# A change to a kernel

A Trainium2 kernel in raw Bass. Each change is traced through the code before it is run; then its result is given, and at the end why.

## The inputs

From the reference program:

~~~python
D_MODEL = 1024
BATCH = 1
SEQ = 512
DEPTH = 1
DEC_BATCH = 8
DEC_SEQ = 1
PAST_LEN = 4096
PAGE_SIZE = 128
D_RNN = D_MODEL
RG_BLOCKS = 16
RG_BW = D_RNN // RG_BLOCKS
CONV_W = 4
RG_C = 8.0
GLA_HEADS = 4
GLA_DK = D_MODEL // 2
GLA_DV = D_MODEL
GLA_DKH = GLA_DK // GLA_HEADS
GLA_DVH = GLA_DV // GLA_HEADS
GLA_RANK = 16
GLA_TAU = 16.0
GLA_CHUNK = 64
N_GROUPS = 4
EXP_PER_GROUP = 8
N_EXPERTS = N_GROUPS * EXP_PER_GROUP
D_EXPERT = 512
TOP_K = 2
MOE_BLOCK = 128
ALPHA = (2.0 * DEPTH) ** 0.25
BETA = (8.0 * DEPTH) ** -0.25
LN_EPS = 1e-5
RMS_EPS = 1e-6
N_IN = 2 * D_RNN + 2 * GLA_DK + 2 * GLA_DV + GLA_RANK + 2 * D_MODEL
kernel_name = 'hawk_gla_hiermoe_deepnorm_adaln_step'
F32 = jnp.float32
~~~

The reference program's inputs, by name, type and shape:

~~~text
x_prompt: float32 [1, 512, 1024]
x_sample: float32 [8, 1, 1024]
state_conv: float32 [1, 8, 3, 1024]
state_rglru: float32 [1, 8, 1024]
state_gla: float32 [1, 8, 4, 128, 256]
c_prompt: float32 [1, 1024]
c_sample: float32 [8, 1024]
w_mod: float32 [1, 1024, 6144]
b_mod: float32 [1, 6144]
w_in: float32 [1, 1024, 7184]
b_in: float32 [1, 7184]
conv_w: float32 [1, 4, 1024]
conv_b: float32 [1, 1024]
rg_wa: float32 [1, 16, 64, 64]
rg_ba: float32 [1, 1024]
rg_wx: float32 [1, 16, 64, 64]
rg_bx: float32 [1, 1024]
rg_lambda: float32 [1, 1024]
gla_wa2: float32 [1, 16, 512]
gla_ba: float32 [1, 512]
gla_norm_g: float32 [1, 256]
p_a: float32 [1, 1024, 1024]
p_b: float32 [1, 1024, 1024]
w_o: float32 [1, 1024, 1024]
ln1_g: float32 [1, 1024]
ln1_b: float32 [1, 1024]
w_grp: float32 [1, 1024, 4]
b_grp: float32 [1, 4]
w_exp: float32 [1, 1024, 32]
b_exp: float32 [1, 32]
we_gate: float32 [1, 32, 1024, 512]
we_up: float32 [1, 32, 1024, 512]
we_down: float32 [1, 32, 512, 1024]
ln2_g: float32 [1, 1024]
ln2_b: float32 [1, 1024]
~~~

## The kernel

This version passes the check below. Parts that the changes do not touch are left out, as marked.

~~~python
from contextlib import ExitStack
import concourse.bass as bass
from concourse import mybir
F32 = mybir.dt.float32
I32 = mybir.dt.int32
ACT = mybir.ActivationFunctionType
ALU = mybir.AluOpType
AX = mybir.AxisListType.X
P = 128
D = 1024
KD = D // P
T = 512
NS = 8
# ... lines 14 to 19 stand in the diff
DVH = 256
CH = 64
NCH = T // CH
RANK = 16
TAU = 16.0
NG = 4
EPG = 8
NE = NG * EPG
DE = 512
CAP = 64
PAIRS = 2 * NT
NBLK = 48
TW = NBLK + 2
SPLITS = 9
OOB = 1 << 20
ALPHA = 2.0 ** 0.25
LN_EPS = 1e-5
RMS_EPS = 1e-6
BIG = 1e30
WT = KD * 512
# ... lines 40 to 47 left out
R_BIN = 49
R_MISC = 56
ROWS = 57
def plan_jobs():
    jobs = [("pack", 0)] + [("xt", i) for i in range(TILES)]
# ... lines 53 to 66 left out
    jobs += [("ss", 0), ("ss", 1), ("gg", 0), ("ss", 2), ("gg", 1), ("ss", 3)]
    jobs += [("gg", c) for c in range(2, 8)]
    for a, b in (("ga", "pa"), ("gb", "pb")):
# ... lines 70 to 80 stand in the diff
WTILES = ([("w_mod", m * 512) for m in range(12)]
          + [("w_in", c) for c in (0, 1024, 512, 1536, 2048, 2560, 3072, 3584, 4096, 4608)]
          + [("w_in", 5136), ("p_a", 0), ("w_in", 5136 + 512), ("p_a", 512)]
# ... lines 84 to 88 left out
def ring_plan():
    last, turns, plan = {}, {}, []
# ... lines 91 to 96 left out
RING = ring_plan()
def build(nc, t, outs):
    (y_prompt, y_sample, new_conv_p, new_rg_p, new_gla_p, new_conv_s, new_rg_s, new_gla_s) = outs
    hf_dram = nc.dram_tensor("hf_scratch", (NT, D), F32, kind="Internal").ap()
    table_dram = nc.dram_tensor("table_scratch", (CAP * TW, 2), I32, kind="Internal").ap()
    pair_dram = nc.dram_tensor("pair_scratch", (PAIRS, D), F32, kind="Internal").ap()
    with ExitStack() as ctx:
        sem_names = {}
        def sem(name):
            sem_names[name] = ctx.enter_context(nc.semaphore(name))
            return sem_names[name]
        MEM = 53100
        mem = ctx.enter_context(nc.sbuf_tensor("mem", [P, MEM], F32))
        ps = ctx.enter_context(nc.psum_tensor("ps", [P, 8, 512], F32))
        def area(at, *shape):
            n = 1
            for s in shape:
                n *= s
            v = mem[:, at:at + n]
            if len(shape) == 2:
                v = v.rearrange("p (a b) -> p a b", b=shape[1])
            if len(shape) == 3:
                v = v.rearrange("p (a b c) -> p a b c", b=shape[1], c=shape[2])
            return v
        ring = [area(s * WT, KD, 512) for s in range(6)]
        B = 3 * WT
# ... lines 123 to 134 left out
        Z0 = A0 + 8320
# ... lines 136 to 144 left out
        S = [area(Z0, HEADS, DVH), area(Z0 + 1040, HEADS, DVH)]
# ... lines 146 to 148 left out
        sq = [area(TB + 1040 * j, 2, NT) for j in range(2)]
        rms = [area(Z0 + 2080 + NT * j, NT) for j in range(2)]
        gt = [area(Z0 + 3120 + NT * j, NT) for j in range(2)]
        bc = area(A0, 4, D)
        lnp = area(A0 + 4160, 2, D)
        hf = [area(A0 + 4160 + 2048 + 1024 * j, D) for j in range(2)]
        lt = [area(B + 4160 + 1024 * j, D) for j in range(2)]
        hfT = [area(B + 1024 * j, KD, P) for j in range(2)]
        xT = [area(Z0 + 512 * j, KD, CAP) for j in range(2)]
        sg = [area(Z0 + 1024 + 512 * j, DE) for j in range(2)]
        act = [area(Z0 + 2048 + 512 * j, DE) for j in range(2)]
        acT = [area(Z0 + 3072 + 256 * j, 4, CAP) for j in range(2)]
        xg = [area(A0 + 4160 + 1024 * j, D) for j in range(2)]
        yb = [area(A0 + 4160 + 2048 + 1024 * j, D) for j in range(2)]
        ln2 = area(0, 2, D)
        yp = [area(WT + 2048 * i, 2, D) for i in range(TILES)]
        ft = [area(4 * WT + 1024 * j, D) for j in range(TILES)]
        small = [Z0 + 4160]
        def keep(*shape):
            n = 1
            for s in shape:
                n *= s
            v = area(small[0], *shape)
            small[0] += n
            assert small[0] <= MEM, small[0]
            return v
        ident = keep(P)
        ones = keep(P)
        upper = keep(P)
# ... lines 178 to 183 left out
        route_w = keep(KD, NG + NE)
# ... lines 185 to 190 left out
        ela = keep(HEADS, NS)
        dec = keep(HEADS, NCH)
        bt = keep(HEADS, NCH)
# ... lines 194 to 199 stand in the diff
        v_samp = area(2 * WT, D)
        v_samp = keep(D)
        rt = [TB]
        def rtmp(*shape):
            n = 1
            for s in shape:
                n *= s
            v = area(rt[0], *shape)
            rt[0] += n
            assert rt[0] <= TB + 3968
            return v
# ... lines 211 to 216 left out
        g_m = rtmp(12, TILES)
        ml = rtmp(TILES, NE)
        e_eq = rtmp(TILES, NE)
# ... lines 220 to 225 stand in the diff
        many = rtmp(NE, SPLITS)
        prod = rtmp(TILES, 2, NE)
        r1 = rtmp(TILES, 2)
        b1 = rtmp(TILES, 2)
        q1 = rtmp(TILES, 2)
        ge = rtmp(TILES * 2, SPLITS - 1)
        blk_f = rtmp(NBLK)
        iota_i = rtmp(64)
# ... lines 234 to 243 stand in the diff
        oobt = area(2 * WT, TW * 2).bitcast(I32)
        outrow = area(2 * WT + 1024, 2, D)
        job_done = sem("job_done")
# ... lines 247 to 258 left out
        act_step = sem("act_step")
        dve_step = sem("dve_step")
        xn_ready = sem("xn_ready")
        rstd_q = sem("rstd_q")
# ... lines 263 to 310 left out
        hf_ready = sem("hf_ready")
        hf_out = [sem(f"hf_out{j}") for j in range(2)]
        hfT_ready = sem("hfT_ready")
# ... lines 314 to 322 left out
        blocks_ready = sem("blocks_ready")
        pair = lambda name: [sem(f"{name}{j}") for j in range(2)]
        we_in = [sem(f"we_in{s}") for s in range(6)]
# ... lines 326 to 328 left out
        moved = pair("moved")
        xt_done = pair("xt_done")
        xT_ready = pair("xT_ready")
        gu_done = sem("gu_done")
# ... lines 333 to 335 left out
        acT_ready = pair("acT_ready")
        dn_done = sem("dn_done")
        y_ready = pair("y_ready")
        started = sem("started")
# ... lines 340 to 345 stand in the diff
        fin_q = sem("fin_q")
        fin_a = sem("fin_a")
        norm_ready = sem("norm_ready")
        y_out_ready = sem("y_out_ready")
        out_sem = sem("out_sem")
        STARTS_AT_ONE = [s for l in (xt_done, xT_ready, act_ready, tr_done, acT_ready, y_ready)
                         for s in l]
        def rows(i):
            return P if i < 4 else NS
        def slot_banks(job):
            s = 2 * (INDEX[job] % 3)
            return ps[:, s:s + 2, :]
# ... lines 358 to 361 left out
        def await_job(eng, job):
            eng.wait_ge(job_done, INDEX[job] + 1)
# ... lines 364 to 367 left out
        def _(sp):
            sp.dma_start(x_tok[0:NS, 4, :], t["x_sample"].rearrange("b o d -> (b o) d")).then_inc(x_in, 16)
            sp.dma_start(x_tok[:, 0:4, :], t["x_prompt"][0].rearrange("(i p) d -> p i d", p=P)).then_inc(x_in, 16)
            def load_tile(n):
                name, col = WTILES[n]
                s, before, _ = RING[n]
                if before is not None:
                    sp.wait_ge(w_used, before + 1)
# ... lines 376 to 379 left out
            def load_state(b):
                if b >= 2:
                    sp.wait_ge(st_out[b % 2], 16 * (b // 2))
                    sp.wait_ge(job_done, INDEX[("os", b - 2)] + 1)
                else:
                    sp.wait_ge(job_done, INDEX[("kt", 3)] + 1)
# ... lines 386 to 400 left out
            sp.dma_start(new_conv_p[0, 0], outrow[0:3, 0, :]).then_inc(out_sem, 16)
            sp.dma_start(new_conv_s[0, :, 2, :], outrow[3:11, 0, :]).then_inc(out_sem, 16)
# ... lines 403 to 432 stand in the diff
                sp.dma_start(yp[i][0:r], pair_dram[2 * P * i:2 * P * i + 2 * r, :].rearrange("(p k) d -> p k d", k=2))\
                  .then_inc(yp_in[i], 16)
            for v, name in enumerate(("ln2_g", "ln2_b")):
                sp.dma_start(ln2[:, v, :], t[name][0:1, :].to_broadcast([P, D])).then_inc(ln2_in, 16)
            for i in range(TILES):
                sp.wait_ge(y_out_ready, i + 1)
                r = rows(i)
                dst = y_prompt[0][i * P:i * P + r, :] if i < 4 else y_sample.rearrange("b o d -> (b o) d")
                sp.dma_start(dst, ft[i][0:r, :]).then_inc(out_sem, 16)
            sp.wait_ge(out_sem, 16 * (4 + TILES))
            sp.wait_ge(s_out, 16)
            for j in range(2):
                sp.wait_ge(st_out[j], 16 * (NS // 2))
        @block.gpsimd
        def _(pool):
            steps = [0]
            def link(ins):
                steps[0] += 1
                ins.then_inc(pool_step, 1)
                pool.wait_ge(pool_step, steps[0])
# ... lines 453 to 481 left out
            pool.iota(oobt[0:CAP, :], pattern=[[0, TW * 2]], base=OOB, channel_multiplier=0).then_inc(oob_ready, 1)
            pool.wait_ge(oob_ready, 1)
            pool.dma_start(table_dram.rearrange("(p b) c -> p (b c)", p=CAP), oobt[0:CAP, :]).then_inc(table_clear, 16)
# ... lines 485 to 492 left out
            link(pool.iota(ii[:, 0:NBLK], pattern=[[1, NBLK]], base=0, channel_multiplier=0))
            link(pool.tensor_copy(blk_f[:], ii[:, 0:NBLK]))
            for k in range(2):
# ... lines 496 to 501 stand in the diff
            pool.sem_inc(gu_done, 2)
            pool.sem_inc(dn_done, 2)
# ... lines 504 to 506 left out
            for i in range(TILES):
                for k in range(2):
                    pool.indirect_dma_start(
                        table_dram, bass.IndirectOffsetOnAxis(ap=addr_i[0:rows(i), i, k:k + 1], axis=0),
                        payload[0:rows(i), i, k, :], None).then_inc(table_filled, 16)
# ... lines 512 to 515 left out
            for j in range(2):
                h = TW // 2
                pool.dma_start(idx[0:CAP, j * h:j * h + h, :], tv[:, j * h:j * h + h, :]).then_inc(moved[j], 16)
            pool.wait_ge(moved[0], 16)
            pool.wait_ge(moved[1], 16)
            for j in range(2):
                pool.wait_ge(hf_out[j], 16 * (3 - j))
            def gather(j):
                pool.sem_inc(pool_turns, 1)
# ... lines 525 to 527 left out
            for j in range(2):
                pool.tensor_copy(gidx[j][0:CAP, :], idx[0:CAP, j, 0:1]).then_inc(idx_copied, 1)
                pool.wait_ge(idx_copied, j + 1)
                gather(j)
            pool.wait_ge(blocks_ready, 1)
            n = pool.value_load(plan[0:1, N_BLK:N_BLK + 1], min_val=0, max_val=NBLK)
            with pool.Fori(0, NBLK // 2) as i:
                for j in range(2):
                    with pool.If(n > i * 2 + j):
# ... lines 537 to 541 left out
                        pool.wait_ge(moved[j], i * 16 + 16)
# ... lines 543 to 545 left out
                        pool.wait_ge(y_ready[j], i * 2 + 3)
                        pool.sem_inc(pool_turns, 1)
# ... lines 548 to 559 stand in the diff
            def link(ins):
                steps[0] += 1
                ins.then_inc(act_step, 1)
                sc.wait_ge(act_step, steps[0])
# ... lines 564 to 575 left out
            sc.dma_start(mod_sb[0:9, :], t["b_mod"][0:1, :].to_broadcast([9, 6 * D])).then_inc(bmod_in, 16)
            sc.dma_start(alpha_w[:], t["w_in"][0][:, 5120:5136].rearrange("(k p) n -> p k n", p=P)).then_inc(small_in, 16)
            sc.dma_start(route_w[:, :, 0:NG], t["w_grp"][0].rearrange("(k p) n -> p k n", p=P)).then_inc(small_in, 16)
            sc.dma_start(route_w[:, :, NG:NG + NE], t["w_exp"][0].rearrange("(k p) n -> p k n", p=P)).then_inc(small_in, 16)
            sc.dma_start(route_b[:, 0:NG], t["b_grp"][0:1, :].to_broadcast([P, NG])).then_inc(small_in, 16)
            sc.dma_start(route_b[:, NG:NG + NE], t["b_exp"][0:1, :].to_broadcast([P, NE])).then_inc(small_in, 16)
            sc.dma_start(new_conv_s[0, :, 0:2, :], t["state_conv"][0][:, 1:3, :]).then_inc(s_out, 16)
            await_job(sc, ("pack", 0))
# ... lines 584 to 587 left out
            for i in range(TILES + 1):
                if i < TILES:
                    sc.wait_ge(rstd_q, i + 1)
                    sc.activation(mv[0:rows(i), 2:3], mv[0:rows(i), 1:2], ACT.Sqrt).then_inc(rstd_a, 1)
# ... lines 592 to 602 left out
            for k in range(KD):
                sc.activation(hT[:, k, 0:T], hT[:, k, 0:T], ACT.Identity, bias=modT[:, k, 8:9],
                              scale=modT[:, 8 + k, 8:9]).then_inc(hT_act, 1)
# ... lines 606 to 613 left out
            for g in range(2):
                for c in range(4 * g, 4 * g + 4):
                    await_job(sc, ("rx", c))
                    link(sc.activation(halves(A[:, c, :]), two_halves(("rx", c)), ACT.Identity,
                                       bias=fp[:, c, R_BIN:R_BIN + 1]))
# ... lines 619 to 622 left out
                for c in range(4 * g, 4 * g + 4):
                    await_job(sc, ("ry", c))
                    link(sc.activation(halves(O[:, c, :]), two_halves(("ry", c)), ACT.Gelu_apprx_tanh,
                                       bias=fp[:, c, R_BIN + 1:R_BIN + 2]))
# ... lines 627 to 634 left out
                    for name, job, row in (("r", "ra", R_BA), ("i", "ri", R_BX)):
                        await_job(sc, (job, c))
                        link(sc.activation(halves(rg[name][c % 2]), two_halves((job, c)), ACT.Sigmoid,
                                           bias=fp[:, c, row:row + 1]))
# ... lines 639 to 642 left out
            for c in range(8):
                await_job(sc, ("qk", c))
                sc.activation(halves(Q[:, c, :]), two_halves(("qk", c)), ACT.Identity,
                              bias=fp[:, c, R_BIN + 2:R_BIN + 3]).then_inc(freed(("qk", c)), 1)
            await_job(sc, ("al", 0))
            link(sc.activation(halves(al[0:RANK, :]), two_halves(("al", 0))[0:RANK], ACT.Identity,
                               bias=fp[0:RANK, 6, R_MISC:R_MISC + 1]))
# ... lines 650 to 652 left out
            for c in range(HEADS):
                await_job(sc, ("la", c))
                sc.activation(halves(L[:, c, :]), two_halves(("la", c)), ACT.Identity,
                              bias=fp[:, c, R_MISC:R_MISC + 1]).then_inc(freed(("la", c)), 1)
# ... lines 657 to 665 left out
            for c in range(8):
# ... lines 667 to 669 left out
                link(sc.activation(halves(vf[c % 2]), two_halves(("v", c)), ACT.Identity,
                                   bias=fp[:, c, R_BIN + 3:R_BIN + 4]))
# ... lines 672 to 692 left out
            def gate(c):
# ... lines 694 to 696 left out
                link(sc.activation(halves(gt[c % 2]), two_halves(("gg", c)), ACT.Silu,
                                   bias=fp[:, c, R_BIN + 4:R_BIN + 5]))
# ... lines 699 to 701 left out
            sc.wait_ge(freed(("os", 7)), INDEX[("os", 7)] // 3 + 1)
            for j in range(2):
                sc.wait_ge(st_out[j], 16 * (NS // 2))
# ... lines 705 to 719 left out
            for job, dst, row in (("ga", Z, 5), ("gb", Q, 6)):
                for c in range(KD):
                    await_job(sc, (job, c))
                    link(sc.activation(halves(dst[:, c, :]), two_halves((job, c)), ACT.Sigmoid,
                                       bias=fp[:, c, R_BIN + row:R_BIN + row + 1]))
                    sc.sem_inc(freed((job, c)), 1)
                    sc.sem_inc(sig_ready, 1)
            for k, (job, m) in enumerate((("rlT", 11), ("hlT", 9))):
                await_job(sc, (job, 0))
                if k == 0:
                    sc.wait_ge(table_clear, 16)
                link(sc.activation(outrow[0:m, k, :].rearrange("p (h n) -> p h n", h=2), slot_banks((job, 0))[0:m], ACT.Copy))
                sc.sem_inc(freed((job, 0)), 1)
                sc.sem_inc(outs_ready, 1)
# ... lines 734 to 748 stand in the diff
            sc.activation(g_e[:], g_e[:], ACT.Exp).then_inc(ge_a, 1)
            sc.wait_ge(ge_q, 2)
            sc.activation(g_m[:, 6, :], g_m[:, 5, :], ACT.Exp).then_inc(ge_a, 1)
            sc.wait_ge(blocks_ready, 1)
            sc.wait_ge(started, 1)
            sc.wait_ge(xt_done[0], 2)
            sc.activation(xT[0], ps[:, 0, :].rearrange("p (k n) -> p k n", k=KD), ACT.Copy).then_inc(xT_ready[0], 1)
            n = sc.value_load(plan[0:1, N_BLK:N_BLK + 1], min_val=0, max_val=NBLK)
            with sc.Fori(0, NBLK // 2) as i:
                for j in range(2):
                    with sc.If(n > i * 2 + j):
                        sc.wait_ge(gu_done, i * 2 + (j + 3))
                        sc.wait_ge(act_ready[j], i + 1)
                        sc.activation(sg[j][CAP:2 * CAP, :], ps[0:CAP, 2 + j, :], ACT.Silu).then_inc(sg_ready[j], 1)
                        sc.wait_ge(xt_done[1 - j], i + (2 + j))
                        sc.wait_ge(gu_done, i * 2 + (j + 2))
                        sc.activation(xT[1 - j], ps[:, 1 - j, :].rearrange("p (k n) -> p k n", k=KD), ACT.Copy)\
                          .then_inc(xT_ready[1 - j], 1)
                        sc.wait_ge(tr_done[j], i + 2)
# ... lines 768 to 784 stand in the diff
            def link(ins):
                steps[0] += 1
                ins.then_inc(dve_step, 1)
                v.wait_ge(dve_step, steps[0])
            roots = [0]
            def layer_stats(x, r, ask, answer):
                link(v.bn_stats(stats[0:r, 0, :], x[:, 0:512]))
                link(v.bn_stats(stats[0:r, 1, :], x[:, 512:1024]))
                link(v.bn_aggr(mv[0:r, 0:2], stats[0:r].rearrange("p a b -> p (a b)")))
                v.tensor_scalar_add(mv[0:r, 1:2], mv[0:r, 1:2], LN_EPS).then_inc(ask, 1)
                roots[0] += 1
                v.wait_ge(answer, roots[0])
                link(v.reciprocal(mv[0:r, 3:4], mv[0:r, 2:3]))
            def normalise(out, x, r):
                return v.tensor_scalar(out, x, mv[0:r, 0:1], mv[0:r, 3:4], ALU.subtract, ALU.mult)
            v.wait_ge(x_in, 32)
            for i in range(TILES):
                r = rows(i)
                layer_stats(x_tok[0:r, i, :], r, rstd_q, rstd_a)
                if i >= 2:
                    await_job(v, ("xt", i - 2))
# ... lines 806 to 815 left out
            def add_mod(m):
                await_job(v, ("mod", m))
# ... lines 818 to 906 left out
            for n in range(NCH):
# ... lines 908 to 919 left out
                ds = slot_banks(("ds", n)).rearrange("p b (h w) -> p (b h) w", w=DVH)
# ... lines 921 to 927 left out
                v.sem_inc(freed(("ds", n)), 1)
# ... lines 929 to 967 left out
            for c in range(KD):
                v.wait_ge(sig_ready, c + 1)
                await_job(v, ("pa", c))
                link(v.tensor_tensor(halves(Z[:, c, :]), halves(Z[:, c, :]), two_halves(("pa", c)), ALU.mult))
                v.sem_inc(freed(("pa", c)), 1)
            for c in range(KD):
                v.wait_ge(sig_ready, KD + c + 1)
                await_job(v, ("pb", c))
# ... lines 976 to 979 left out
            for k in range(4):
                await_job(v, ("bc", k))
# ... lines 982 to 987 left out
            def add_route_bias(i):
                r = rows(i)
                await_job(v, ("lg", i))
                if i == 4:
                    v.wait_ge(iotas, 1)
# ... lines 993 to 999 stand in the diff
                uh = u.rearrange("p (h n) -> p h n", h=2)
                x = x_tok[0:r, i, :]
                link(v.tensor_tensor(uh, slot_banks(("wo", i))[0:r], modvec(0, i).rearrange("p (h n) -> p h n", h=2), ALU.mult))
                v.sem_inc(freed(("wo", i)), 1)
                link(v.scalar_tensor_tensor(u, x, ALPHA, u, ALU.mult, ALU.add))
                layer_stats(u, r, rstd_q, rstd_a)
                link(normalise(u, u, r))
# ... lines 1007 to 1023 stand in the diff
            bro = lambda a, n: a.unsqueeze(2).to_broadcast([P, TILES, n])
            j4b = j4.unsqueeze(1).to_broadcast([P, TILES, NG])
# ... lines 1026 to 1056 left out
            v.wait_ge(ge_a, 2)
            link(v.tensor_scalar_add(g_m[:, 8, :], g_m[:, 6, :], 1.0))
            link(v.reciprocal(g_m[:, 8, :], g_m[:, 8, :]))
# ... lines 1060 to 1073 stand in the diff
                b = big[0:1, 0:n, :]
                link(v.tensor_tensor(b, values.unsqueeze(1).to_broadcast([1, n, NE]),
                                     limits.unsqueeze(2).to_broadcast([1, n, NE]), ALU.is_le))
# ... lines 1077 to 1104 left out
            one = lambda c, x, y, o1, o2: link(v.tensor_scalar(plan[0:1, c:c + NBLK], pl_i[0:1, 0:NBLK], x, y, o1, o2))
            link(v.tensor_single_scalar(pl_i[0:1, NBLK:2 * NBLK], pl_i[0:1, 0:NBLK], 1, ALU.bitwise_and))
            link(v.tensor_scalar_mul(plan[0:1, BLK_SLOT:BLK_SLOT + NBLK], pl_i[0:1, NBLK:2 * NBLK], 3 * WT))
# ... lines 1108 to 1127 stand in the diff
                v.wait_ge(yw_ready, i + 1)
                y0 = yp[i][0:r, 0, :]
# ... lines 1130 to 1140 stand in the diff
                n = INDEX[job]
                if n >= 3:
                    pe.wait_ge(slot_free[n % 3], n // 3)
                return slot_banks(job)
            def done(ins):
                ins.then_inc(job_done, 1)
# ... lines 1147 to 1322 left out
                done(ins)
            for job, src, m in (("rlT", rl, 11), ("hlT", hl, 9)):
                out = start((job, 0))
# ... lines 1326 to 1348 stand in the diff
                    for k in range(KD):
# ... lines 1350 to 1369 stand in the diff
                    ins = pe.transpose(ps[:, j, k * CAP:(k + 1) * CAP],
                                       xg[j][0:CAP, :].rearrange("s (p k) -> s k p", k=KD)[:, k, :], ident[0:CAP, 0:CAP])
                ins.then_inc(xt_done[j], 1)
            def gate_up(j, slot):
# ... lines 1374 to 1377 left out
                ins.then_inc(gu_done, 1)
            def down(j, slot):
                wd = ring[3 * slot + 2].rearrange("p k n -> p (k n)").rearrange("p (k n) -> p k n", k=4)
                for k in range(4):
                    for q in range(2):
                        ins = pe.matmul(ps[CAP * q:CAP * q + CAP, 4 + j, :], acT[j][:, k, :],
                                        wd[:, k, q * 512:(q + 1) * 512], start=(k == 0), stop=(k == 3))
                ins.then_inc(dn_done, 1)
            pe.wait_ge(started, 1)
            pe.wait_ge(blocks_ready, 1)
# ... lines 1388 to 1401 stand in the diff
                        for slot in range(2):
                            with pe.If(lies < 1 if slot == 0 else lies > 0):
                                gate_up(j, slot)
# ... lines 1405 to 1410 stand in the diff
                        for k in range(4):
                            ins = pe.transpose(ps[:, 6 + j, k * CAP:(k + 1) * CAP],
# ... lines 1413 to 1425 stand in the diff
        "we_down", "ln2_g", "ln2_b"]
_OUTS = [(1, T, D), (NS, 1, D), (1, 1, CONV - 1, D), (1, 1, D), (1, 1, HEADS, DKH, DVH), (1, NS, CONV - 1, D),
         (1, NS, D), (1, NS, HEADS, DKH, DVH)]
# ... lines 1429 to 1442 left out
~~~

## The check

Each version is built for the chip and then run in the instruction-level simulator with its race detector on. The run must end, and the outputs must be finite and agree with the reference within bounds. A version can fail by a data race, a semaphore race, a deadlock, NaN or inf, wrong values, a read of memory that it has not written, or a refusal by the build. The simulator fills memory that was never written with NaN and refuses most reads of bytes that still belong to an earlier tile.

## Change 1, to the kernel above

~~~diff
--- before.py
+++ after.py
@@ -14,6 +14,7 @@
 NT = T + NS
 HALF = NT // 2
 TILES = 5
+ORDER = (4, 0, 1, 2, 3)
 CONV = 4
 HEADS = 4
 DKH = 128
@@ -70,11 +71,11 @@
         for g in range(2):
             jobs += [(a, c) for c in range(4 * g, 4 * g + 4)] + [(b, c) for c in range(4 * g, 4 * g + 4)]
     jobs += [("bc", v) for v in range(4)] + [("rlT", 0), ("hlT", 0)]
-    for i in range(TILES):
-        jobs.append(("wo", i))
-        if i >= 1:
-            jobs += [("ht", i - 1), ("lg", i - 1)]
-    jobs += [("ht", 4), ("lg", 4), ("rk", 0)]
+    for p in range(TILES):
+        jobs.append(("wo", ORDER[p]))
+        if p >= 1:
+            jobs += [("ht", ORDER[p - 1]), ("lg", ORDER[p - 1])]
+    jobs += [("ht", ORDER[4]), ("lg", ORDER[4]), ("rk", 0)]
     return jobs
 JOBS = plan_jobs()
 INDEX = {job: n for n, job in enumerate(JOBS)}
@@ -194,6 +195,7 @@
         stats = keep(2, 6)
         mv = keep(4)
         wpair = keep(TILES, 2)
+        fmv = keep(TILES, 4)
         wa2 = area(2 * WT + 2048, 512)
         al = area(2 * WT + 2560, NT)
         scan_mask = area(2 * WT + 3080, NT)
@@ -220,6 +222,7 @@
         OH = rtmp(TILES, 2, NE)
         M = rtmp(TILES, NE)
         rank = rtmp(TILES, NE)
+        before = rtmp(TILES + 1, NE)
         cnt = rtmp(5, NE)
         pl_f = rtmp(2 * NBLK)
         pl_i = rtmp(2 * NBLK).bitcast(I32)
@@ -234,10 +237,10 @@
         addr_f = rtmp(TILES, 2)
         addr_i = keep(TILES, 2).bitcast(I32)
         payload = keep(TILES, 2, 2).bitcast(I32)
-        plan = area(Z0 + 3720, 3 * NBLK + 2 * NE + 2).bitcast(I32)
+        plan = area(Z0 + 3720, 3 * NBLK + 2 * NE + 4).bitcast(I32)
         BLK_SLOT, BLK_IN0, BLK_IN1 = 0, NBLK, 2 * NBLK
         LD_EXPERT, LD_AFTER = 3 * NBLK, 3 * NBLK + NE
-        N_BLK, N_LD = 3 * NBLK + 2 * NE, 3 * NBLK + 2 * NE + 1
+        N_BLK, N_LD, N_EVEN, N_ODD = (3 * NBLK + 2 * NE + k for k in range(4))
         idx = area(Z0 + 3584, TW, 2).bitcast(I32)
         gidx = [area(Z0 + 3700 + j, 1).bitcast(I32) for j in range(2)]
         sidx = [area(Z0 + 3702 + j, 1).bitcast(I32) for j in range(2)]
@@ -340,6 +343,7 @@
         scattered = sem("scattered")
         pe_turns = sem("pe_turns")
         pool_turns = sem("pool_turns")
+        sp_turns = sem("sp_turns")
         ln2_in = sem("ln2_in")
         yp_in = [sem(f"yp_in{i}") for i in range(TILES)]
         yw_ready = sem("yw_ready")
@@ -403,30 +407,47 @@
             sp.wait_ge(outs_ready, 2)
             sp.dma_start(new_rg_p[0], outrow[0:1, 1, :]).then_inc(out_sem, 16)
             sp.dma_start(new_rg_s[0], outrow[1:9, 1, :]).then_inc(out_sem, 16)
-            for i in range(TILES):
-                sp.wait_ge(hf_ready, i + 1)
-                sp.dma_start(hf_dram[i * P:i * P + rows(i), :], hf[i % 2][0:rows(i), :]).then_inc(hf_out[i % 2], 16)
+            for m in range(3):
+                sp.sem_inc(we_in[3 + m], 16)
+            def load_expert(slot, m, e):
+                w = t[("we_gate", "we_up", "we_down")[m]][0, bass.ds(e, 1) if not isinstance(e, int) else slice(e, e + 1)]
+                to = ring[3 * slot + m]
+                if m < 2:
+                    sp.dma_start(to, w.rearrange("o (p k) n -> p (o k) n", p=P)).then_inc(we_in[3 * slot + m], 16)
+                else:
+                    sp.dma_start(to.rearrange("p k n -> p (k n)"), w.rearrange("o (p k) n -> p (o k n)", p=P))\
+                      .then_inc(we_in[3 * slot + m], 16)
+            def store_hf(p):
+                i = ORDER[p]
+                sp.wait_ge(hf_ready, p + 1)
+                sp.dma_start(hf_dram[i * P:i * P + rows(i), :], hf[p % 2][0:rows(i), :]).then_inc(hf_out[p % 2], 16)
+            sp.wait_ge(out_sem, 16 * 4)
+            load_expert(0, 2, 0)
+            for p in range(4):
+                store_hf(p)
+            sp.wait_ge(job_done, INDEX[("wo", ORDER[4])] + 1)
+            load_expert(0, 0, 0)
+            load_expert(0, 1, 0)
+            load_expert(1, 0, 1)
+            store_hf(4)
+            sp.wait_ge(job_done, INDEX[("lg", ORDER[4])] + 1)
+            load_expert(1, 1, 1)
+            sp.wait_ge(blocks_ready, 1)
+            load_expert(1, 2, 1)
             sp.wait_ge(loads_ready, 1)
             sp.wait_ge(started, 1)
             n = sp.value_load(plan[0:1, N_LD:N_LD + 1], min_val=0, max_val=NE)
-            sp.wait_ge(out_sem, 16 * 4)
-            for m in range(3):
-                sp.sem_inc(we_in[3 + m], 16)
-            with sp.Fori(0, NE // 2) as i:
+            with sp.Fori(1, NE // 2) as i:
                 for j in range(2):
                     with sp.If(n > i * 2 + j):
                         e = sp.value_load(plan[0:1, bass.ds(i * 2 + (j + LD_EXPERT), 1)], min_val=0, max_val=NE - 1)
                         after = sp.value_load(plan[0:1, bass.ds(i * 2 + (j + LD_AFTER), 1)], min_val=0, max_val=NBLK)
-                        sp.wait_ge(gu_done, after + 2)
-                        for s, w in ((0, "we_gate"), (1, "we_up")):
-                            sp.dma_start(ring[3 * j + s], t[w][0, bass.ds(e, 1)].rearrange("o (p k) n -> p (o k) n", p=P))\
-                              .then_inc(we_in[3 * j + s], 16)
-                        sp.wait_ge(dn_done, after + 2)
-                        if j == 1:
-                            sp.wait_ge(blocks_ready, 1)
-                        sp.dma_start(ring[3 * j + 2].rearrange("p k n -> p (k n)"),
-                                     t["we_down"][0, bass.ds(e, 1)].rearrange("o (p k) n -> p (o k n)", p=P))\
-                          .then_inc(we_in[3 * j + 2], 16)
+                        for m in range(3):
+                            if m != 1:
+                                sp.wait_ge(gu_done if m == 0 else dn_done, after + 2)
+                                sp.sem_inc(sp_turns, 1)
+                            sp.wait_ge(we_in[3 * j + m], i * 16 + 16 * j)
+                            load_expert(j, m, e)
             sp.wait_ge(scattered, 1)
             for i in range(TILES):
                 r = rows(i)
@@ -496,6 +517,7 @@
                 link(pool.iota(payload[:, :, k, 0], pattern=[[P, TILES]], base=0, channel_multiplier=1))
                 link(pool.iota(payload[:, :, k, 1], pattern=[[2 * P, TILES]], base=k, channel_multiplier=2))
             link(pool.memset(LG[:, 4, :], 0.0))
+            link(pool.memset(before[:, 0, :], 0.0))
             pool.sem_inc(iotas, 1)
             for s in STARTS_AT_ONE:
                 pool.sem_inc(s, 1)
@@ -548,12 +570,17 @@
                         pool.indirect_dma_start(
                             pair_dram, bass.IndirectOffsetOnAxis(ap=sidx[j][0:CAP, 0:1], axis=0),
                             yb[j][0:CAP, :], None, bounds_check=PAIRS - 1, oob_is_err=False).then_inc(moved[j], 16)
-            with pool.Fori(0, NBLK // 2) as i:
-                for j in range(2):
-                    with pool.If(n > i * 2 + j):
-                        pool.wait_ge(moved[j], i * 16 + 32)
-                        pool.sem_inc(pool_turns, 1)
+            for j, at in ((0, N_EVEN), (1, N_ODD)):
+                m = pool.value_load(plan[0:1, at:at + 1], min_val=0, max_val=NBLK // 2)
+                pool.wait_ge(moved[j], m * 16 + 16)
+                pool.sem_inc(pool_turns, 1)
             pool.sem_inc(scattered, 1)
+            pool.wait_ge(ln2_in, 32)
+            for i in range(TILES):
+                r = rows(i)
+                pool.wait_ge(norm_ready, i + 1)
+                link(pool.tensor_tensor(yp[i][0:r, 1, :], yp[i][0:r, 1, :], ln2[0:r, 0, :], ALU.mult))
+                pool.tensor_tensor(ft[i][0:r, :], yp[i][0:r, 1, :], ln2[0:r, 1, :], ALU.add).then_inc(y_out_ready, 1)
         @block.scalar
         def _(sc):
             steps = [0]
@@ -734,15 +761,15 @@
             sc.wait_ge(z_ready, KD)
             for v, name in enumerate(("ln1_g", "ln1_b")):
                 sc.dma_start(lnp[:, v, :], t[name][0:1, :].to_broadcast([P, D])).then_inc(lnp_in, 16)
-            for i in range(TILES):
+            for p, i in enumerate(ORDER):
                 for k in range(2):
-                    sc.wait_ge(rstd_q, TILES + 2 * i + k + 1)
+                    sc.wait_ge(rstd_q, TILES + 2 * p + k + 1)
                     sc.activation(mv[0:rows(i), 2:3], mv[0:rows(i), 1:2], ACT.Sqrt).then_inc(rstd_a, 1)
                 await_job(sc, ("ht", i))
-                if i >= 2:
-                    await_job(sc, ("lg", i - 2))
+                if p >= 2:
+                    await_job(sc, ("lg", ORDER[p - 2]))
                 v = slot_banks(("ht", i)).rearrange("p h (k n) -> p (h k) n", k=4)[:, :, 0:rows(i)]
-                link(sc.activation(hfT[i % 2][:, :, 0:rows(i)], v, ACT.Copy))
+                link(sc.activation(hfT[p % 2][:, :, 0:rows(i)], v, ACT.Copy))
                 sc.sem_inc(freed(("ht", i)), 1)
                 sc.sem_inc(hfT_ready, 1)
             sc.wait_ge(ge_q, 1)
@@ -768,17 +795,20 @@
                         sc.wait_ge(dn_done, i * 2 + (j + 1))
                         sc.activation(acT[j], ps[:, 6 + j, 0:4 * CAP].rearrange("p (k n) -> p k n", k=4), ACT.Copy)\
                           .then_inc(acT_ready[j], 1)
-                        sc.wait_ge(dn_done, i * 2 + (j + 3))
-                        sc.wait_ge(moved[j], i * 16 + 16)
-                        sc.activation(yb[j][0:CAP, 512:1024], ps[CAP:2 * CAP, 4 + j, :], ACT.Copy).then_inc(y_ready[j], 1)
-            for i in range(TILES):
+            def weigh(i):
                 r = rows(i)
                 sc.wait_ge(yp_in[i], 16)
                 sc.activation(yp[i][0:r, 0, :], yp[i][0:r, 0, :], ACT.Copy, scale=wpair[0:r, i, 0:1]).then_inc(yw_ready, 1)
+            weigh(0)
             for i in range(TILES):
                 r = rows(i)
-                sc.wait_ge(fin_q, i + 1)
-                sc.activation(mv[0:r, 2:3], mv[0:r, 1:2], ACT.Sqrt).then_inc(fin_a, 1)
+                if i + 1 < TILES:
+                    weigh(i + 1)
+                sc.wait_ge(fin_q, 2 * i + 1)
+                sc.activation(fmv[0:r, i, 2:3], fmv[0:r, i, 1:2], ACT.Sqrt).then_inc(fin_a, 1)
+                sc.wait_ge(fin_q, 2 * i + 2)
+                sc.activation(yp[i][0:r, 1, :], yp[i][0:r, 0, :], ACT.Identity, bias=fmv[0:r, i, 2:3],
+                              scale=fmv[0:r, i, 3:4]).then_inc(norm_ready, 1)
         @block.vector
         def _(v):
             steps = [0]
@@ -993,7 +1023,7 @@
                 link(v.tensor_tensor(LG[0:r, i, :], slot_banks(("lg", i))[0:r, 0, 0:NG + NE], route_b[0:r, :], ALU.add))
                 v.sem_inc(freed(("lg", i)), 1)
             v.wait_ge(lnp_in, 32)
-            for i in range(TILES):
+            for p, i in enumerate(ORDER):
                 r = rows(i)
                 await_job(v, ("wo", i))
                 u = lt[0][0:r, :]
@@ -1007,17 +1037,17 @@
                 link(v.tensor_tensor(u, u, lnp[0:r, 0, :], ALU.mult))
                 link(v.tensor_tensor(x, u, lnp[0:r, 1, :], ALU.add))
                 layer_stats(x, r, rstd_q, rstd_a)
-                if i >= 2:
-                    v.wait_ge(hf_out[i % 2], 16 * (i // 2))
-                    await_job(v, ("ht", i - 2))
-                h = hf[i % 2][0:r, :]
+                if p >= 2:
+                    v.wait_ge(hf_out[p % 2], 16 * (p // 2))
+                    await_job(v, ("ht", ORDER[p - 2]))
+                h = hf[p % 2][0:r, :]
                 link(normalise(h, x, r))
                 link(v.tensor_tensor(h, h, modvec(2, i), ALU.mult))
                 link(v.tensor_tensor(h, h, modvec(1, i), ALU.add))
                 v.sem_inc(hf_ready, 1)
-                if i >= 1:
-                    add_route_bias(i - 1)
-            add_route_bias(4)
+                if p >= 1:
+                    add_route_bias(ORDER[p - 1])
+            add_route_bias(ORDER[4])
             v.wait_ge(iotas, 1)
             GL = LG[:, :, 0:NG]
             EL = LG[:, :, NG:NG + NE].rearrange("p t (g e) -> p t g e", g=NG)
@@ -1060,14 +1090,17 @@
             link(v.tensor_tensor(wpair[:, :, 0], g_m[:, 8, :], g_m[:, 2, :], ALU.mult))
             link(v.tensor_tensor(wpair[:, :, 1], wpair[:, :, 0], g_m[:, 6, :], ALU.mult))
             await_job(v, ("rk", 0))
-            rk = slot_banks(("rk", 0))[:, 0, 0:(TILES + 1) * NE].rearrange("p (t e) -> p t e", e=NE)
-            link(v.tensor_copy(rank[:], rk[:, 0:TILES, :]))
-            cb = rk[:, TILES, :].unsqueeze(2).to_broadcast([P, NE, SPLITS])
+            rk = slot_banks(("rk", 0))[:, :, 0:TILES * NE].rearrange("p h (t e) -> p h t e", e=NE)
+            for i in range(TILES):
+                link(v.tensor_tensor(before[:, i + 1, :], before[:, i, :], rk[:, 1, i, :], ALU.add))
+            link(v.tensor_tensor(rank[:], rk[:, 0], before[:, 0:TILES, :], ALU.add))
+            cb = before[:, TILES, :].unsqueeze(2).to_broadcast([P, NE, SPLITS])
             link(v.tensor_tensor(many[:], cb, m64.unsqueeze(1).to_broadcast([P, NE, SPLITS]), ALU.is_gt))
             link(v.tensor_reduce(cnt[:, 0, :], many[:], AX, ALU.add))
             link(v.tensor_tensor_scan(cnt[:, 1, :], ones[:, 0:NE], cnt[:, 0, :], 0.0, ALU.mult, ALU.add))
             link(v.tensor_tensor(cnt[:, 2, :], cnt[:, 1, :], cnt[:, 0, :], ALU.subtract))
             link(v.tensor_scalar_min(cnt[:, 3, :], cnt[:, 0, :], 1.0))
+            link(v.tensor_scalar(cnt[:, 3, 0:2], cnt[:, 0, 0:2], 0.0, 1.0, ALU.mult, ALU.add))
             link(v.tensor_tensor_scan(cnt[:, 4, :], ones[:, 0:NE], cnt[:, 3, :], 0.0, ALU.mult, ALU.add))
             big = area(Z0 + 1024, NBLK, NE)
             def counted(limits, values, weights, n, out):
@@ -1108,20 +1141,33 @@
             for at, plus in ((BLK_IN0, 2), (BLK_IN1, 3)):
                 link(v.tensor_scalar_add(pl_i[0:1, NBLK:2 * NBLK], pl_i[0:1, 0:NBLK], plus))
                 link(v.tensor_single_scalar(plan[0:1, at:at + NBLK], pl_i[0:1, NBLK:2 * NBLK], 1, ALU.logical_shift_right))
+            for at, plus in ((N_EVEN, 1), (N_ODD, 0)):
+                link(v.tensor_scalar_add(pl_i[0:1, 0:1], plan[0:1, N_BLK:N_BLK + 1], plus))
+                link(v.tensor_single_scalar(plan[0:1, at:at + 1], pl_i[0:1, 0:1], 1, ALU.logical_shift_right))
             v.sem_inc(blocks_ready, 1)
             n = v.value_load(plan[0:1, N_BLK:N_BLK + 1], min_val=0, max_val=NBLK)
-            with v.Fori(0, NBLK // 2) as i:
+            def take_result(i, j):
+                v.wait_ge(dn_done, i * 2 + (j + 3))
+                v.wait_ge(moved[j], i * 16 + 16)
+                for q in range(2):
+                    v.tensor_copy(yb[j][0:CAP, q * 512:(q + 1) * 512], ps[CAP * q:CAP * q + CAP, 4 + j, :])\
+                     .then_inc(y_ready[j], 1)
+            def two_blocks(i):
                 for j in range(2):
                     with v.If(n > i * 2 + j):
                         v.wait_ge(sg_ready[j], i + 1)
                         v.wait_ge(tr_done[j], i + 1)
                         v.tensor_tensor(act[j][0:CAP, :], sg[j][CAP:2 * CAP, :], ps[CAP:2 * CAP, 2 + j, :], ALU.mult)\
                          .then_inc(act_ready[j], 1)
-                        v.wait_ge(dn_done, i * 2 + (j + 3))
-                        v.wait_ge(moved[j], i * 16 + 16)
-                        v.tensor_copy(yb[j][0:CAP, 0:512], ps[0:CAP, 4 + j, :]).then_inc(y_ready[j], 1)
-            v.wait_ge(ln2_in, 32)
-            roots[0] = 0
+                    if j == 1:
+                        with v.If(n > i * 2):
+                            take_result(i, 0)
+                    elif not isinstance(i, int):
+                        with v.If(n > i * 2 - 1):
+                            take_result(i - 1, 1)
+            two_blocks(0)
+            with v.Fori(1, NBLK // 2) as i:
+                two_blocks(i)
             for i in range(TILES):
                 r = rows(i)
                 x = x_tok[0:r, i, :]
@@ -1130,11 +1176,15 @@
                 link(v.scalar_tensor_tensor(y0, yp[i][0:r, 1, :], wpair[0:r, i, 1:2], y0, ALU.mult, ALU.add))
                 link(v.tensor_tensor(y0, y0, modvec(3, i), ALU.mult))
                 link(v.scalar_tensor_tensor(y0, x, ALPHA, y0, ALU.mult, ALU.add))
-                layer_stats(y0, r, fin_q, fin_a)
-                link(normalise(y0, y0, r))
-                link(v.tensor_tensor(y0, y0, ln2[0:r, 0, :], ALU.mult))
-                link(v.tensor_tensor(ft[i][0:r, :], y0, ln2[0:r, 1, :], ALU.add))
-                v.sem_inc(y_out_ready, 1)
+                link(v.bn_stats(stats[0:r, 0, :], y0[:, 0:512]))
+                link(v.bn_stats(stats[0:r, 1, :], y0[:, 512:1024]))
+                link(v.bn_aggr(fmv[0:r, i, 0:2], stats[0:r].rearrange("p a b -> p (a b)")))
+                link(v.tensor_scalar_add(fmv[0:r, i, 1:2], fmv[0:r, i, 1:2], LN_EPS))
+                v.sem_inc(fin_q, 1)
+                v.wait_ge(fin_a, i + 1)
+                link(v.reciprocal(fmv[0:r, i, 3:4], fmv[0:r, i, 2:3]))
+                link(v.scalar_tensor_tensor(fmv[0:r, i, 2:3], fmv[0:r, i, 0:1], -1.0, fmv[0:r, i, 3:4], ALU.mult, ALU.mult))
+                v.sem_inc(fin_q, 1)
         @block.tensor
         def _(pe):
             def start(job):
@@ -1326,23 +1376,24 @@
                 for k in range(KD):
                     ins = pe.transpose(out[0:m, k // 4, (k % 4) * P:(k % 4 + 1) * P], src[:, k, :], ident[:])
                 done(ins)
-            def route(i):
+            def route(p):
+                i = ORDER[p]
                 r = rows(i)
-                pe.wait_ge(hf_ready, i + 1)
+                pe.wait_ge(hf_ready, p + 1)
                 out = start(("ht", i))
                 for k in range(KD):
-                    ins = pe.transpose(out[:, k // 4, (k % 4) * P:(k % 4) * P + r], hf[i % 2][0:r, k * P:(k + 1) * P],
+                    ins = pe.transpose(out[:, k // 4, (k % 4) * P:(k % 4) * P + r], hf[p % 2][0:r, k * P:(k + 1) * P],
                                        ident[0:r, 0:r])
                 done(ins)
-                pe.wait_ge(hfT_ready, i + 1)
+                pe.wait_ge(hfT_ready, p + 1)
                 out = start(("lg", i))
                 for k in range(KD):
-                    ins = pe.matmul(out[0:r, 0, 0:NG + NE], hfT[i % 2][:, k, 0:r], route_w[:, k, :],
+                    ins = pe.matmul(out[0:r, 0, 0:NG + NE], hfT[p % 2][:, k, 0:r], route_w[:, k, :],
                                     start=(k == 0), stop=(k == KD - 1))
                 done(ins)
             pe.wait_ge(z_ready, KD)
             wo = [weight_tile(), weight_tile()]
-            for i in range(TILES):
+            for p, i in enumerate(ORDER):
                 r = rows(i)
                 out = start(("wo", i))
                 for h in range(2):
@@ -1350,20 +1401,15 @@
                         ins = pe.matmul(out[0:r, h, :], Z[:, k, i * P:i * P + r], wo[h][:, k, :],
                                         start=(k == 0), stop=(k == KD - 1))
                 done(ins)
-                if i >= 1:
-                    route(i - 1)
+                if p >= 1:
+                    route(p - 1)
             route(4)
             pe.wait_ge(m_ready, 1)
             out = start(("rk", 0))
-            for i in range(TILES + 1):
-                o = out[:, 0, i * NE:(i + 1) * NE]
-                for k in range(min(i, TILES)):
-                    r = rows(k)
-                    pe.matmul(o, ones[0:r, :], M[0:r, k, :], start=(k == 0), stop=(i == TILES and k == TILES - 1))
-                if i < TILES:
-                    r = rows(i)
-                    pe.matmul(o, upper[0:r, :], M[0:r, i, :], start=(i == 0), stop=True)
-            done(pe.matmul(out[:, 0, 480:512], ones[:], M[:, 0, :], start=True, stop=True))
+            for h, w in enumerate((upper, ones)):
+                pe.matmul(out[:, h, 0:4 * NE], w[:], M[:, 0:4, :].rearrange("p t e -> p (t e)"), start=True, stop=True)
+                ins = pe.matmul(out[:, h, 4 * NE:5 * NE], w[0:NS, :], M[0:NS, 4, :], start=True, stop=True)
+            done(ins)
             def transpose_rows(j):
                 pe.sem_inc(pe_turns, 1)
                 for k in range(KD):
@@ -1388,14 +1434,25 @@
             pe.wait_ge(xg_in[0], 16)
             transpose_rows(0)
             n = pe.value_load(plan[0:1, N_BLK:N_BLK + 1], min_val=0, max_val=NBLK)
-            with pe.Fori(0, NBLK // 2) as i:
+            def weights_of(b):
+                return (pe.value_load(plan[0:1, bass.ds(b + BLK_SLOT, 1)], min_val=0, max_val=3 * WT),
+                        pe.value_load(plan[0:1, bass.ds(b + BLK_IN0, 1)], min_val=1, max_val=NE),
+                        pe.value_load(plan[0:1, bass.ds(b + BLK_IN1, 1)], min_val=1, max_val=NE))
+            def finish(i, j):
+                pe.wait_ge(acT_ready[j], i + 2)
+                pe.wait_ge(y_ready[j], i * 2 + 1)
+                lies, in0, in1 = weights_of(i * 2 + j)
+                pe.wait_ge(we_in[2], in0 * 16)
+                pe.wait_ge(we_in[5], in1 * 16)
+                for slot in range(2):
+                    with pe.If(lies < 1 if slot == 0 else lies > 0):
+                        down(j, slot)
+            def two_blocks(i):
                 for j in range(2):
                     with pe.If(n > i * 2 + j):
                         pe.wait_ge(xT_ready[j], i + 2)
                         pe.wait_ge(act_ready[j], i + 1)
-                        lies = pe.value_load(plan[0:1, bass.ds(i * 2 + j + BLK_SLOT, 1)], min_val=0, max_val=3 * WT)
-                        in0 = pe.value_load(plan[0:1, bass.ds(i * 2 + j + BLK_IN0, 1)], min_val=1, max_val=NE)
-                        in1 = pe.value_load(plan[0:1, bass.ds(i * 2 + j + BLK_IN1, 1)], min_val=1, max_val=NE)
+                        lies, in0, in1 = weights_of(i * 2 + j)
                         for m in range(2):
                             pe.wait_ge(we_in[m], in0 * 16)
                             pe.wait_ge(we_in[3 + m], in1 * 16)
@@ -1405,6 +1462,13 @@
                         pe.wait_ge(xg_in[1 - j], i * 16 + 16 * (1 + j))
                         pe.wait_ge(xT_ready[1 - j], i + (1 + j))
                         transpose_rows(1 - j)
+                    if j == 1:
+                        with pe.If(n > i * 2):
+                            finish(i, 0)
+                    elif not isinstance(i, int):
+                        with pe.If(n > i * 2 - 1):
+                            finish(i - 1, 1)
+                    with pe.If(n > i * 2 + j):
                         pe.wait_ge(act_ready[j], i + 2)
                         pe.wait_ge(acT_ready[j], i + 1)
                         pe.sem_inc(pe_turns, 1)
@@ -1413,13 +1477,9 @@
                                                act[j][0:CAP, :].rearrange("s (p k) -> s k p", k=4)[:, k, :],
                                                ident[0:CAP, 0:CAP])
                         ins.then_inc(tr_done[j], 1)
-                        pe.wait_ge(acT_ready[j], i + 2)
-                        pe.wait_ge(y_ready[j], i * 2 + 1)
-                        pe.wait_ge(we_in[2], in0 * 16)
-                        pe.wait_ge(we_in[5], in1 * 16)
-                        for slot in range(2):
-                            with pe.If(lies < 1 if slot == 0 else lies > 0):
-                                down(j, slot)
+            two_blocks(0)
+            with pe.Fori(1, NBLK // 2) as i:
+                two_blocks(i)
 _INS = ["x_prompt", "x_sample", "state_conv", "state_rglru", "state_gla", "c_prompt", "c_sample", "w_mod", "b_mod",
         "w_in", "b_in", "conv_w", "conv_b", "rg_wa", "rg_ba", "rg_wx", "rg_bx", "rg_lambda", "gla_wa2", "gla_ba",
         "gla_norm_g", "p_a", "p_b", "w_o", "ln1_g", "ln1_b", "w_grp", "b_grp", "w_exp", "b_exp", "we_gate", "we_up",
~~~

### Trace

Step 1, the hunks in order.
- `ORDER = (4, 0, 1, 2, 3)` is added, and the `wo`/`ht`/`lg` jobs follow it.
- `fmv` (20 words), `before` (192 words of `rtmp`) and `N_EVEN`, `N_ODD` in `plan` are new; `sp_turns` is a new semaphore.
- SP loads experts 0 and 1 early through `load_expert`, into `ring[0..5]`, between the `store_hf` calls; its dynamic loop starts at 1.
- Pool clears `before`, waits once per parity on `moved`, and does the last scale and add into `ft`.
- ACT follows `ORDER`, loses the `yb` copy, and gains the final normalisation (`norm_ready`).
- DVE follows `ORDER`, sums `before`, forces `cnt[:, 3, 0:2]` to 1, makes both `yb` copies, and is skewed by one block.
- PE follows `ORDER`, rewrites `rk`, and delays `down` by one block.

Step 2, job order. Jobs end with `wo 3` (p = 4), `ht 2`, `lg 2` (p = 3), `ht 3`, `lg 3` (p = 4), `rk`. PE runs `wo` at p = 4, then `route(3)`, then `route(4)`. This matches `plan_jobs`, so `start` and `done` stay in step. Double buffers go by p: `hf[p % 2]` is reused after `hf_out[p % 2] >= 16 * (p // 2)` and the `ht` job of p - 2. At p = 4 that is 32 on `hf_out[0]`, from p = 0 and p = 2. Closed.

Step 3, `rk`. For each h there are two matmuls with `start=True` in one bank on columns 0:128 and 128:160. Each is complete alone. The Trainium skill's PSUM page says that such a start clears bits and not data, so the first columns survive. DVE builds `before[i+1] = before[i] + rk[:, 1, i]`. Row 0 is cleared by pool before `iotas`, which DVE has awaited. Closed.

Step 4, the skewed expert loop. With b = 2i + j, PE does `gate_up(b)`, `transpose_rows` for b+1, `down(b-1)`, then the activation transposes of b.
- b = 0: `two_blocks(0)` has no earlier block to finish; block 0 finishes in the j == 1 part, after the rows of block 2.
- b = 16 with n = 17: at i = 8, `If(n > 16)` runs `finish(8, 0)`, though block 17 does not exist.
- b = 17 with n = 18: at i = 9, `If(n > 17)` runs `finish(8, 1)`.
- Block 47 would have no finish, but 1040 pairs give at most floor((1040 + 32·63)/64) = 47 blocks, indices 0 to 46.

`finish` waits `acT_ready[j] >= i + 2`, which ACT gives after `tr_done[j]`. It also waits `y_ready[j] >= 2i + 1`: one at the start plus two per taken block. DVE takes b-1 after the activation product of b, the same order as PE. ACT writes `acT[j]` for b after `dn_done >= b + 1`, that is, block b-2. The scatter is last in pool's printed iteration, after the `y_ready` wait; the gather's lines are left out. No cycle appears in the printed lines.

Step 5, the result copies. Both halves are now DVE copies of 64 partitions, from `ps[CAP*q:...]` to `yb[j][0:CAP]`, one PSUM input each. The `moved[j] >= 16i + 16` wait protects `yb`, and pool's `2i + 3` needs both increments. Closed.

Step 6, expert counts. The first two loads are experts 0 and 1 even if empty, so `cnt[:, 3, 0:2]` = 0·x + 1 = 1 makes the scan agree. `we_in[3..5]` start at 16. The dynamic wait at i = 1 is 16 for j = 0 and 32 for j = 1, which the static loads give. The list arithmetic is partly left out; nothing printed contradicts it.

Step 7, where the early loads land. `WT = KD * 512` = 4096 words; `ring[s]` is words 4096s to 4096s + 4095. `load_expert(slot, m, e)` writes `ring[3 * slot + m]`.
- `load_expert(0, 2, 0)` writes `ring[2]`, words 8192 to 12287. `outrow` lies there; `sp.wait_ge(out_sem, 16 * 4)` covers its four stores. `oobt` was read before `table_clear`, which ACT awaited before writing `outrow`. Closed for those two.
- `load_expert(0, 0, 0)` and `(0, 1, 0)` write `ring[0]`, `ring[1]` after the last `wo`. The slots of the `w_o` tiles are left out, but their last reader is that job.
- `load_expert(1, 0, 1)` writes `ring[3]`, words 12288 to 16383.
- `load_expert(1, 1, 1)` writes `ring[4]`, words 16384 to 20479, after the last `lg`.
- `load_expert(1, 2, 1)` writes `ring[5]` after `blocks_ready`.

Step 8, who still uses `ring[3]` and `ring[4]`? `B = 3 * WT` = 12288.
- `hfT = [area(B + 1024 * j, KD, P) ...]` covers words 12288 to 14335, wholly inside `ring[3]`.
- `lt = [area(B + 4160 + 1024 * j, D) ...]` covers 16448 to 18495, inside `ring[4]`.

So `ring[4]` needs the end of DVE's `u` work at p = 4, and `ring[3]` needs the end of the `lg` jobs. The second wait, on `lg`, stands before the `ring[4]` load, which is safe. Does anything equally late stand before the `ring[3]` load?

Step 9, the order of that load by hand. SP runs `sp.wait_ge(job_done, INDEX[("wo", ORDER[4])] + 1)`, then three loads, the third into `ring[3]`, and only then `store_hf(4)`. When that wait opens, PE has finished `wo 3` and starts `route(3)`: it transposes into `ht 2`. ACT then runs `sc.activation(hfT[p % 2][:, :, 0:rows(i)], v, ACT.Copy)` at p = 3, writing words 13312 to 14335, and PE reads them as the `lg 2` operand. At p = 4 ACT writes words 12288 to 13311 and PE reads them for `lg 3`. All four accesses follow `wo 3` on PE's queue or wait on a job behind it.

Step 10, is there an ordering the other way? ACT's waits before those writes are `rstd_q`, `ht` of this p and `lg` of p - 2. PE's before `lg` are `hfT_ready` and `start`'s slot wait. None involves `we_in[3]`, whose first reader is PE's expert loop, far later. SP's only guard is the `wo` job. Hence the DMA into `ring[3]` and ACT's writes and PE's reads of `hfT` are ordered in neither direction. The transfer is 2 MiB, so it can still be landing while the logits are made. The conflict does not depend on the routing data.

Step 11, the remaining places. The final stage: DVE writes `fmv[.., i, 0:2]`, raises `fin_q` to 2i + 1, ACT takes the root, DVE forms 1/std and -mean/std, raises 2i + 2, and ACT normalises `y0`. Pool waits `norm_ready`, multiplies SBUF operands and raises `y_out_ready`. Each hand-over has its semaphore. `plan` ends at Z0 + 3720 + 212 = Z0 + 3932, below `small` at Z0 + 4160. The full `rtmp` and `keep` totals cannot be formed; growth is small.

Step 12, weighing. The job order, `rk`, the skewed loop and the final stage hold in the printed lines. The fault is `load_expert(1, 0, 1)` behind the `wo` wait only, while `hfT` in the same words is written and read for p = 3 and p = 4. It is met on every schedule as unordered accesses, before the expert loop. Wrong logits could follow, but the detector should report the race first. The forecast is a data race in SBUF.

Verdict before the run: it fails with a data race (chance of passing: 4 in 100).

### Result

The version failed with a data race.

~~~text
RaceCondition: Single-core race (core 0)
WRITE(mem) without proper synchronization with prior op WRITE(mem) that updates we_in3 to 32, but this WRITE only waited on we_in3 >= 0. The prior op is SDMA packets on HWDGE queue of SP (qSPDynamicHW) engines 0,1,2,3,4,5,6,7,8,9,10,11,12,13,14,15 (#62 on engine 0).
Prior Instruction I-179 :  SP DMACopy out=[dt.float32@mem_set+12288:[[53100, 128], [1, 4096]]] in=[dt.float32@in_we_gate_set+524288:[[4096, 128], [1, 4096]]] queue=qSPDynamicHW mode=Copy oob_is_err=True cce_op=AluOpType.bypass single_packet=False ant_dge_precooked=True  update:S[we_in3]+=16
Current Instruction I-1221 : ACT Activation wait:S[job_done]>=165 out=[dt.float32@mem_set+13312:[[53100, 128], [1, 1024]]] in=[dt.float32@ps_set+1024:[[4096, 128], [1, 1024]], 0, 1, 0] func=ActivationFunctionType.Copy  update:S[act_step]++1
~~~

## Trying a fix

Steps 9 and 10 found it: I-179 is `load_expert(1, 0, 1)`, writing words 12288 to 16383 and raising `we_in3` to 32; I-1221 is ACT's copy into `hfT[1]` at 13312. The load has to wait for the last `lg` job, as its `ring[4]` neighbour does.

~~~diff
--- before.py
+++ after.py
@@ -429,7 +429,7 @@
             load_expert(0, 0, 0)
             load_expert(0, 1, 0)
-            load_expert(1, 0, 1)
             store_hf(4)
             sp.wait_ge(job_done, INDEX[("lg", ORDER[4])] + 1)
+            load_expert(1, 0, 1)
             load_expert(1, 1, 1)
             sp.wait_ge(blocks_ready, 1)
~~~

The last `lg` job follows every ACT write and PE read of `hfT`, so the moved load is ordered after all of them. The number of increments on `we_in[3]` is unchanged, and no printed wait between the old and new place needs that load, so no cycle arises. The other early loads keep their guards. What remains is a second fault hidden so far, in left-out areas or in the skewed loop; that keeps the estimate below certainty. Chance of passing: 82 in 100.

The patched version passed the check.

The patched version passed, which bears out the missing order, though it was not run on a chip. The patch cures the fault: the load now follows the job that reads `hfT` last. It gives up the overlap of this load with the last routing jobs; the other early loads keep their places. "has to wait" is too strong: moving `hfT` out of `ring[3]` could also remove the conflict. No other printed place shows the same slip.

## Why change 1 failed

The rule is that a DMA write needs an order with every access to its destination words, and a wait covers only what comes before the counted increment. The copy and the reads come after `wo 3`, and neither ACT nor PE waits for the load before them.

Before the change, `sp.wait_ge(loads_ready, 1)` stood ahead of every expert load.

A chip is likely harmed too (not run): the Trainium skill's overview page calls unsynced access to the same memory a real hazard, and weights could replace router inputs or be overwritten.

The trace in hindsight. The forecast was right. Steps 8 to 10 decided it. The message confirms step 9's ACT write at p = 3; its p = 4 accesses and PE reads were not reported.

Two wordings are false. Step 1, "between the `store_hf` calls": three of the six early loads stand there; one precedes them all and two follow. Step 10, "SP's only guard is the `wo` job": SP has also passed `hf_ready` up to 4 and `out_sem`, neither of which covers the copy.

Steps 4, 6 and 7 leaned partly on left-out lines (gather, list arithmetic, `w_o` slots). The patched version keeps that code and passed, so those doubts are settled for the check.

To carry over. When a change moves a DMA load earlier, list every named area that shares its destination words, and check for every reader and writer of each that either the load is ordered after it or it is ordered after the load's completion.
